# A change to a kernel

A Trainium2 kernel in raw Bass. Each change is traced through the code before it is run; then its result is given, and at the end why.

## The inputs

From the reference program:

~~~python
D_MODEL = 1024
BATCH = 1
SEQ = 256
DEPTH = 2
MLA_HEADS = 6
MLA_Q_RANK = 384
MLA_KV_RANK = 256
MLA_NOPE = 64
MLA_ROPE = 32
MLA_QK = MLA_NOPE + MLA_ROPE
MLA_V = 64
DIFF_HEADS = 4
DIFF_QK = 64
DIFF_V = 2 * DIFF_QK
GQA_HEADS = 6
GQA_KV_HEADS = 2
GQA_GROUP = GQA_HEADS // GQA_KV_HEADS
GQA_DIM = 64
GRID_W = 64
Q_BLOCK = 128
ROPE_THETA = 10000.0
EPS = 1e-6
FFN_HIDDEN = -(-(8 * D_MODEL) // (3 * 256)) * 256
IN_SIZES = [
    MLA_Q_RANK, MLA_KV_RANK, MLA_ROPE,
    DIFF_HEADS * 2 * DIFF_QK, DIFF_HEADS * 2 * DIFF_QK, DIFF_HEADS * DIFF_V,
    GQA_HEADS * GQA_DIM, GQA_KV_HEADS * GQA_DIM, GQA_KV_HEADS * GQA_DIM,
]
IN_WIDTH = sum(IN_SIZES)
IN_OFFSETS = [int(v) for v in np.cumsum(IN_SIZES)[:-1]]
MIX_WIDTH = MLA_HEADS * MLA_V + DIFF_HEADS * DIFF_V + GQA_HEADS * GQA_DIM
POOL_GROUPS = 4
POOL_WINDOWS = (2, 4, 8, 16)
POOL_WIDTH = 3 * D_MODEL // 8
POOL_GROUP_DIM = POOL_WIDTH // POOL_GROUPS
CONV_WIDTH = 3 * D_MODEL // 8
HEAD_DIM = 64
CONV_K = 3
def setup_inputs(seed=0):
    out = dict(first_inputs(seed))
    for name, value in second_inputs(seed + 1).items():
        if name != "x":
            out[name + "_2"] = value
    return out
def setup_inputs(seed=0):
    import zlib
    import numpy as np
    out = dict(_drawn_inputs(seed))
    spreads = {}
    factors = {'mla_q_norm': 8.0,
     'mla_kv_norm': 8.0,
     'mla_q_gain': 8.0,
     'mla_k_gain': 8.0,
     'diff_q_gain': 2.79,
     'diff_out_gain': 2.895,
     'gqa_q_gain': 8.0,
     'gqa_k_gain': 8.0,
     'norm_mix_pre_2': 3.499,
     'norm_mix_post_2': 5.174,
     'pool_scale_2': 4.071,
     'norm_mem_pre_2': 5.235,
     'norm_mem_post_2': 5.22,
     'norm_memkv_2': 3.581,
     'norm_ffn_pre_2': 3.696,
     'norm_ffn_post_2': 5.362}
    for name, (base, spread) in spreads.items():
        noise = np.random.default_rng([zlib.crc32(name.encode()), seed]).standard_normal(out[name].shape)
        drawn = base * np.exp(spread * noise) if base else spread * noise
        out[name] = __import__('jax').numpy.asarray(drawn.astype(out[name].dtype))
    for name, factor in factors.items():
        out[name] = (out[name] * factor).astype(out[name].dtype)
    return out
~~~

## The kernel

This version passes the check below. Parts that the changes do not touch are left out, as marked.

~~~python
import math
from contextlib import ExitStack
import numpy as np
import concourse.bass as bass
from concourse import mybir
F32 = mybir.dt.float32
F32R = mybir.dt.float32r
I32 = mybir.dt.int32
ALU = mybir.AluOpType
ACT = mybir.ActivationFunctionType
AX = mybir.AxisListType
P = 128
DM = 1024
T = 256
QT = T // P
DEPTH = 2
KD = DM // P
EPS = 1e-6
PAIR = 2 * T
MLA_H, MLA_QR, MLA_KVR, NOPE, ROPE, MLA_V = 6, 384, 256, 64, 32, 64
MLA_QK = NOPE + ROPE
DIF_H, DIF_D = 4, 64
DIF_V = 2 * DIF_D
GQA_H, GQA_KV, GQA_D = 6, 2, 64
# ... lines 25 to 38 left out
PG = CW // NP_
# ... lines 40 to 42 left out
DH, DHD = 4, 64
# ... lines 44 to 54 left out
BANKS = 3
# ... lines 56 to 59 left out
def turn(pairs):
# ... lines 61 to 65 left out
def constants():
    cols = {}
    def put(name, a):
        full = np.zeros((P, a.shape[1]), np.float32)
        full[: a.shape[0]] = a
        cols[name] = full
    pos = np.arange(T)
# ... lines 73 to 79 stand in the diff
        for i in range(ROT // 2):
            inv[h * DHD + i] = inv[h * DHD + ROT // 2 + i] = freq[i]
    put("inv_freq", inv)
    def tables(name, parts, size):
        c, s, pairs = np.ones((size, T), np.float32), np.zeros((size, T), np.float32), []
# ... lines 85 to 107 left out
    at, n = {}, 0
    for k, a in cols.items():
        at[k] = (n, n + a.shape[1])
        n += a.shape[1]
    return at, np.ascontiguousarray(np.concatenate(list(cols.values()), 1))
class Stream:
    def __init__(self):
        self.blocks, self.used = [], []
    def add(self, source, row, rows, cols):
# ... lines 117 to 119 left out
        place = (len(self.used) - 1, self.used[-1], rows, width)
# ... lines 121 to 131 left out
        for source, row, cols, (c, o, rows, width) in self.blocks:
# ... lines 133 to 138 left out
    def __init__(self, name, stream, source, operand, cols, rows, feature=True, cut=False, slot=0, part=None):
# ... lines 140 to 147 left out
def first_jobs(stream):
# ... lines 149 to 153 left out
    full = even(KD)
# ... lines 155 to 188 left out
def second_jobs(stream):
# ... lines 190 to 194 left out
    full = even(KD)
# ... lines 196 to 244 left out
    at, n = {}, 0
    for name, c in gain_columns(block):
        at[name] = n
# ... lines 248 to 250 left out
    at, n = gain_places(block)
# ... lines 252 to 271 left out
class Signals:
    def __init__(self, ctx, nc, known, before=None, layers=1):
        self.ctx, self.nc, self.known, self.before, self.layers = ctx, nc, known or {}, before, layers
# ... lines 275 to 280 left out
    def mark(self, what, key=0):
        keys = self.marks.setdefault(what, [])
        assert key not in keys, (what, key)
        keys.append(key)
        self.last[self.writing] = what, key
        return self.sem(what), 1
    def own(self, layer):
        return self.at(layer, *self.last[self.writing])
    def previous(self, layer, what):
        return self.sem(what), layer * len(self.known.get(what, "?")) + self.start(what)
# ... lines 291 to 295 left out
    def at(self, layer, what, key=0):
        keys = self.known.get(what, [key])
        return self.sem(what), layer * len(keys) + keys.index(key) + 1 + self.start(what)
    def a_layer_before(self, layer, what, key=0):
        keys = self.known.get(what, [key])
        return self.sem(what), (layer - 1) * len(keys) + keys.index(key) + 1 + self.start(what)
# ... lines 302 to 305 left out
def transformer(nc, known, stream_a, jobs_a, stream_b, jobs_b, const_at,
                x_in, mem_in, pos_in, w_a, w_b, gains_a, gains_b, consts, out):
    ctx = ExitStack()
    with ctx:
# ... lines 310 to 316 left out
        def place(name, cols, dt=F32, at=None):
            cols = (cols,) if isinstance(cols, int) else cols
            n = math.prod(cols)
            if at is None:
                at = cursor[0]
                cursor[0] += -(-n // 8) * 8
            assert at + n <= end, (name, at + n, end)
            t = nc.alloc_sbuf_tensor_at(name, [P, *cols], dt, offset=base + 4 * at)
            return t
# ... lines 326 to 328 left out
            def place(self, name, cols, dt=F32):
                cols = (cols,) if isinstance(cols, int) else cols
                t = place(name, cols, dt, self.at)
                self.at += -(-math.prod(cols) // 8) * 8
                return t
# ... lines 334 to 337 left out
        Y = place("y", (KD, T))
        SQ = place("squares", (KD, T))
# ... lines 340 to 350 stand in the diff
        ROW = place("row", 64)
        _, na = gain_places(0)
# ... lines 353 to 357 left out
        K0 = const_at["cos_mla"][0]
        CM = place("const", K0)
# ... lines 360 to 366 stand in the diff
            a, b = const_at[name]
            return CB[:, a - KB[0]:b - KB[0]]
# ... lines 369 to 435 left out
        bank = [ctx.enter_context(nc.psum_tensor(f"bank{i}", [P, PAIR], F32)) for i in range(BANKS)]
# ... lines 437 to 442 left out
        arrived = {0: [ctx.enter_context(nc.semaphore(f"a_arrived{i}")) for i in range(RAW)],
                   1: [ctx.enter_context(nc.semaphore(f"b_arrived{i}")) for i in range(RAW)]}
        loaded = {n: ctx.enter_context(nc.semaphore(f"loaded_{n}"))
# ... lines 446 to 449 left out
        class Plan:
# ... lines 451 to 456 left out
            def bank(self, name):
                return bank[self.uses[name] % BANKS]
# ... lines 459 to 464 left out
        def split_hi(pl, act, l, upto):
            s = pl.s
            while pl.hi_next < min(upto + 1, pl.stream.chunks):
                c = pl.hi_next
                n = pl.stream.used[c]
                act.wait_ge(*arrival(pl.number, l, c))
                if c < SPLIT:
                    act.wait_ge(*s.last_user(l, "split_free", c, SPLIT))
                else:
                    act.wait_ge(*s.at(l, "split_free", c - SPLIT))
                nc.scalar.activation(whi[c % SPLIT][:, 0:n], raw[c % RAW][:, 0:n], ACT.Copy).then_inc(*s.mark("weights_hi", c))
                pl.hi_next += 1
# ... lines 477 to 581 left out
        def vector_wide(pl, dve, l, name, dst):
            s = pl.s
            dve.wait_ge(*s.at(l, "filled", name))
# ... lines 585 to 596 stand in the diff
                if ready:
                    if tag == "n1":
                        act.wait_ge(*s.a_layer_before(l, *ready(k)))
# ... lines 600 to 614 stand in the diff
            branch = {"p1": "out", "p2": "mo", "p3": "down"}.get(tag)
            return ("y_sq", f"{branch}{pair}") if branch else ("norm_sq", (tag, pair))
        def pool_norm(pl, pool, l, tag):
            s, sq = pl.s, squares_of(tag)
            pool.wait_ge(*s.at(l, *square_mark(tag, 0)))
            pairs = pool_pairs(pl, tag)
            for n in range(1, pairs):
# ... lines 622 to 624 left out
                nc.gpsimd.tensor_tensor(sq[:, 0:2, :], sq[:, 0:2, :], sq[:, 2 * n:2 * n + 2, :], ALU.add).then_inc(*s.mark("sq_pairs", (tag, n)))
            pool.wait_ge(*s.at(l, "sq_pairs", (tag, pairs - 1)))
            nc.gpsimd.tensor_tensor(sq[:, 0, :], sq[:, 0, :], sq[:, 1, :], ALU.add).then_inc(*s.mark("sq_first", tag))
        def pool_pairs(pl, tag):
# ... lines 629 to 636 stand in the diff
            if pool_pairs(pl, tag) == 2:
                nc.vector.tensor_tensor(sq[:, 6:8, :], sq[:, 4:6, :], sq[:, 6:8, :], ALU.add).then_inc(*s.mark("sq_last_pairs", tag))
                dve.wait_ge(*s.at(l, "sq_last_pairs", tag))
            nc.vector.tensor_tensor(sq[:, 6, :], sq[:, 6, :], sq[:, 7, :], ALU.add).then_inc(*s.mark("sq_last", tag))
            dve.wait_ge(*s.at(l, "sq_last", tag))
            dve.wait_ge(*s.at(l, "sq_first", tag))
            nc.vector.tensor_tensor(sq[:, 0, :], sq[:, 0, :], sq[:, 6, :], ALU.add).then_inc(*s.mark("sq_sum", tag))
        def tensor_norm(pl, pe, l, tag):
            s = pl.s
# ... lines 646 to 652 stand in the diff
            ps = start_use(pl, pe, l, f"{tag}_factor")
            pe.wait_ge(*s.at(l, "norm_factor", tag))
            for n in range(parts * QT):
                ins = nc.tensor.matmul(ps[:, n * P:(n + 1) * P], NFACT[:, 2 * n:2 * n + 1].to_broadcast([P, P]), ident, start=True, stop=True)
# ... lines 657 to 674 left out
        eps_col = ROW[:, 63:64]
# ... lines 676 to 717 left out
        def tensor_values(pl, pe, l, h, u):
            s, un = pl.s, h.units[u]
            pe.wait_ge(*s.at(l, "head_probs_t", u))
            o, rows = un["out"]
# ... lines 722 to 760 left out
        def scalar_exp(pl, act, l, h, n):
# ... lines 762 to 771 left out
            for m in range(QT):
                ins = nc.scalar.activation(h.probs[n % 2][:, m, :], score_bank[n % 2][:, m * T:(m + 1) * T], ACT.Exp,
                                           scale=1.0 if f is None else f[:, m:m + 1],
                                           bias=ROW[:, r + m:r + m + 1], accum_out=ROW[:, r + 2 + m:r + 3 + m])
# ... lines 776 to 813 left out
        order_a = [("norm", "n1"), ("spread", "n1")]
# ... lines 815 to 818 left out
        before, before2 = "dq1", "dq0"
        for j in steps:
# ... lines 821 to 823 left out
            if before2 in ("dk0", "dk1", "g1", "uk0", "uk1", "uk2"):
                order_a.append(("spread_keys", before2))
            before, before2 = j, before
        order_a += [("turn", "uk2")] if ("turn", "uk2") not in order_a else []
        order_a += [("lambda", 0), ("map", -1), ("spread_keys", "uk2")]
        between = {9: [("dif_sum", 0), ("job", "uv0"), ("job", "uv1")], 10: [("dif_spread", 0)], 11: [("dif_out", 0)],
# ... lines 830 to 840 stand in the diff
            if name == "kr":
                return ("kr_sq", 0)
# ... lines 843 to 855 left out
        def qk_place(name):
            return next((i,) + q[1:] for i, q in enumerate(qk_jobs) if q[0] == name)
# ... lines 858 to 878 stand in the diff
            "x": (XH, XL, lambda k: ("norm_lo", ("n1", k))), "x2": (XH, XL, lambda k: ("norm_lo", ("n2", k))),
            "cq": (MH, ML, lambda k: ("latent_lo", k)),
# ... lines 881 to 891 left out
        def gqa_head(h):
            kv, half = h // (GQA_H // GQA_KV), h % 2
# ... lines 894 to 898 left out
        def mla_head(h):
            half = h % 2
# ... lines 901 to 911 left out
        def tensor_a(pe, l):
# ... lines 913 to 916 left out
            for kind, name in order_a:
# ... lines 918 to 920 left out
                    tensor_spread(pl, pe, l, name, 2 if name == "latent" else 1)
                elif kind == "spread_keys":
                    i, _, fam, rows = qk_place(name)
                    ps = start_use(pl, pe, l, f"{name}_factor")
                    pe.wait_ge(*s.at(l, "qk_factor", name))
# ... lines 926 to 931 left out
                elif kind == "lambda":
                    ps = start_use(pl, pe, l, "lam_sum")
                    pe.wait_ge(*s.at(l, "lam_prod"))
                    nc.tensor.matmul(ps[:, 0:2], ones[0:DIF_D, :], ROW[0:DIF_D, 40:42], start=True, stop=True).then_inc(*s.mark("filled", "lam_sum"))
# ... lines 936 to 939 left out
                elif kind == "latent":
                    ps = start_use(pl, pe, l, "latent_sum")
                    pe.wait_ge(*s.at(l, "latent_sq", "ckv"))
# ... lines 943 to 954 stand in the diff
                    ps = start_use(pl, pe, l, f"{name}_sum")
                    for n in range(4):
                        ins = nc.tensor.matmul(ps[:, 2 * n:2 * n + 2], sq_of(at)[0:rows, n * P:(n + 1) * P], heads_of, start=True, stop=True)
                    ins.then_inc(*s.mark("filled", f"{name}_sum"))
                    ps = start_use(pl, pe, l, f"{name}_turn")
                    nc.tensor.matmul(ps[0:rows, :], const_a("turn_" + fam)[0:rows, 0:rows],
                                     QK[0:rows, at:at + 2, :].rearrange("p a n -> p (a n)"),
                                     start=True, stop=True).then_inc(*s.mark("filled", f"{name}_turn"))
                elif kind == "map":
                    tensor_map(pl, pe, l, heads_a, name)
                elif kind == "dif_sum":
# ... lines 966 to 972 stand in the diff
                    pe.wait_ge(*s.at(l, "dif_factor"))
                    for j in range(2):
                        ps = start_use(pl, pe, l, f"dif_factor{j}")
# ... lines 976 to 978 left out
                        ins.then_inc(*s.mark("filled", f"dif_factor{j}"))
# ... lines 980 to 984 left out
        def out_a_hi(pl, act, l, u):
            s, h = pl.s, heads_a
            o, rows = h.units[u]["out"]
            ps = h.outs[o % 2]
            if u < 4:
                act.wait_ge(*s.at(l, "head_heads", u))
                nc.scalar.activation(Y[:, u, :], ps[:, 0:T], ACT.Copy, scale=DOUT).then_inc(*s.mark("dif_raw", u))
                nc.scalar.activation(SQ[:, u, :], ps[:, 0:T], ACT.Square).then_inc(*s.mark("dif_sq", u))
# ... lines 993 to 1006 left out
        def scalar_a(act, l):
# ... lines 1008 to 1010 left out
            for kind, name in order_a:
# ... lines 1012 to 1021 left out
                elif kind == "spread":
                    scalar_norm_out(pl, act, l, name, XH)
# ... lines 1024 to 1031 stand in the diff
                        continue
                    ps = pl.bank(name)
                    if name in ("cq0", "cq1", "ckv"):
# ... lines 1035 to 1037 left out
                        if name == "cq0":
                            act.wait_ge(*s.at(l, "norm_lo", ("n1", KD - 1)))
                        nc.scalar.activation(CC[:, a:b, :], src, ACT.Copy).then_inc(*s.mark("latent_raw", name))
                        nc.scalar.activation(Y[:, a:b, :], src, ACT.Square).then_inc(*s.mark("latent_sq", name))
                    elif name == "kr":
                        act.wait_ge(*s.at(l, "filled", name))
                        src = ps[NOPE:MLA_QK, 0:T].rearrange("p (a n) -> p a n", a=1)
                        nc.scalar.activation(QK[NOPE:MLA_QK, 18:24, :], src.to_broadcast([ROPE, 6, T]), ACT.Copy,
                                             scale=gain_a("mla_k_gain")[NOPE:MLA_QK, :]).then_inc(*s.mark("kr_raw"))
                        nc.scalar.activation(KRQ[NOPE:MLA_QK, :, :], src, ACT.Square).then_inc(*s.mark("kr_sq"))
                    elif name in [q[0] for q in qk_jobs]:
                        _, at, fam, rows = next(q for q in qk_jobs if q[0] == name)
                        act.wait_ge(*s.at(l, "filled", name))
                        i = [q[0] for q in qk_jobs].index(name)
                        if i >= 2:
                            act.wait_ge(*s.at(l, "filled", f"{qk_jobs[i - 2][0]}_sum"))
# ... lines 1054 to 1069 left out
                    elif name.startswith("gate"):
# ... lines 1071 to 1073 left out
                            act.wait_ge(*s.at(l, "gated", f"gate{i - 1}"))
                        nc.scalar.activation(TG[:, :], ps[:, :], ACT.Tanh, scale=0.5).then_inc(*s.mark("tanh", i))
                    elif name.startswith("up"):
# ... lines 1077 to 1093 stand in the diff
                        for half in range(2):
                            ins = nc.scalar.activation(KS[half * 64:half * 64 + 64, kv, :], QK[kv * 64:kv * 64 + 64, 11, :], ACT.Copy)
# ... lines 1096 to 1105 stand in the diff
                        act.wait_ge(*s.at(l, "filled", "uv1"))
                        nc.scalar.activation(MH[:, 2 * j:2 * j + 2, :], Y[:, 2 * j:2 * j + 2, :], ACT.Copy).then_inc(*s.mark("dif_hi", j))
            split_hi(pl, act, l, stream_a.chunks)
# ... lines 1109 to 1111 left out
        def vector_a(dve, l):
# ... lines 1113 to 1124 left out
            for kind, name in order_a:
# ... lines 1126 to 1146 left out
                elif kind == "job":
# ... lines 1148 to 1163 left out
                    elif name.startswith("up"):
                        i = int(name[2:])
                        dve.wait_ge(*s.at(l, "tanh", i))
                        nc.vector.scalar_tensor_tensor(out=hid(i), in0=two(TG[:, :]), scalar=1.0, in1=two(pl.bank(f"gate{i}")[:, :]),
                                                       op0=ALU.add, op1=ALU.mult).then_inc(*s.mark("gated", f"gate{i}"))
# ... lines 1169 to 1172 left out
                        dve.wait_ge(*s.at(l, "hidden_hi", i))
                        for t in range(2):
# ... lines 1175 to 1182 stand in the diff
                    cos = const_a("cos_" + fam)[0:rows, :].rearrange("p (a n) -> p a n", a=1).to_broadcast([rows, 2, T])
                    sin = const_a("sin_" + fam)[0:rows, :].rearrange("p (a n) -> p a n", a=1).to_broadcast([rows, 2, T])
                    dve.wait_ge(*s.own(l))
                    dve.wait_ge(*s.at(l, "qk_raw", name))
                    dve.wait_ge(*s.at(l, "filled", f"{name}_turn"))
# ... lines 1188 to 1195 stand in the diff
                    i, at, fam, rows = qk_place(name)
                    dve.wait_ge(*s.at(l, "qk_sum", name))
                    dve.wait_ge(*s.at(l, "filled", f"{name}_factor"))
                    f = pl.bank(f"{name}_factor")
                    if name == "g1":
                        ins = nc.vector.tensor_tensor(QK[:, 11, :], QK[:, 11, :], f[:, T:PAIR], ALU.mult)
                    else:
                        q = QK[0:rows, at:at + 2, :]
                        ins = nc.vector.tensor_tensor(q, q, two(f[0:rows, :]), ALU.mult)
                    ins.then_inc(*s.mark("qk_rope", name))
                elif kind == "map":
                    vector_map(pl, dve, l, heads_a, name)
# ... lines 1208 to 1215 stand in the diff
                        dve.wait_ge(*s.at(l, "dif_raw", 2 * j + 1))
                        nc.vector.tensor_tensor(Y[:, 2 * j:2 * j + 2, :], Y[:, 2 * j:2 * j + 2, :],
                                                two(pl.bank(f"dif_factor{j}")[:, :]), ALU.mult).then_inc(*s.mark("dif_n", j))
# ... lines 1219 to 1227 left out
        order_b = [("norm", "n1"), ("spread", "n1")]
# ... lines 1229 to 1245 left out
        for i in range(4):
            order_b += [("job", f"ma{i}")] + ([("merge", i - 1)] if i else []) + [("job", f"mb{i}"), ("job", f"mc{i}")]
        order_b.append(("merge", 3))
        order_b += [("job", "out0"), ("squares", "mem"), ("job", "out1"), ("adds", "mem"), ("job", "out2"), ("norm", "mem"),
# ... lines 1250 to 1259 stand in the diff
        def free_b(name):
            if name in QK_B:
# ... lines 1262 to 1283 left out
                return ("hidden", int(name[2:]))
            raise KeyError(name)
# ... lines 1286 to 1292 stand in the diff
                uses_b.append((name, free_b(name)))
            elif kind == "turn":
                uses_b.append((f"{name}_turn", ("qk_t2", name)))
        plan_b = Plan(1, B, stream_b, jobs_b, uses_b, {
# ... lines 1297 to 1338 left out
        def tensor_dil_values(pe, l, i):
# ... lines 1340 to 1347 left out
            rows = slice((h % 2) * DHD, (h % 2 + 1) * DHD)
# ... lines 1349 to 1402 left out
        def tensor_b(pe, l):
# ... lines 1404 to 1406 left out
            for kind, name in order_b:
# ... lines 1408 to 1415 left out
                elif kind == "turn":
# ... lines 1417 to 1419 left out
                    nc.tensor.matmul(ps[:, :], const_b("turn_dil"), QKB[:, at:at + 2, :].rearrange("p a n -> p (a n)"),
                                     start=True, stop=True).then_inc(*s.mark("filled", f"{name}_turn"))
# ... lines 1422 to 1432 left out
        def scalar_y(pl, act, l, name):
# ... lines 1434 to 1438 left out
            nc.scalar.activation(SQ[:, 2 * i:2 * i + 2, :], two(ps[:, :]), ACT.Square).then_inc(*s.mark("y_sq", name))
            for k in range(2):
                ins = nc.scalar.activation(Y[:, 2 * i + k, :], ps[:, k * T:(k + 1) * T], ACT.Copy, scale=gain_b(g, 2 * i + k))
            ins.then_inc(*s.mark("y_scaled", name))
# ... lines 1443 to 1451 left out
        def scalar_b(act, l):
            B.writing = "scalar"
            pl, s = plan_b, B
            pl.hi_next = 0
            for kind, name in order_b:
# ... lines 1457 to 1472 stand in the diff
                    act.wait_ge(*s.at(l, "merged", name))
                    nc.scalar.activation(XH[:, 2 * name:2 * name + 2, :], T_of(name), ACT.Copy, scale=0.5).then_inc(*s.mark("merged_hi", name))
# ... lines 1475 to 1481 stand in the diff
                    scalar_squares(pl, act, l, name, X, lambda k: ("x_new", ("p1", k // 2)))
                elif kind == "spread":
                    if name[0] != "p":
                        scalar_norm_out(pl, act, l, name, MNH if name == "mem" else XH)
                elif kind == "job":
# ... lines 1487 to 1509 left out
                    elif name.startswith("pool"):
# ... lines 1511 to 1513 left out
                        for t in range(2):
                            ins = nc.scalar.activation(PIN[0:PG, 2 * j + t, PAD:], ps[0:PG, t * T:(t + 1) * T], ACT.Copy,
                                                       scale=gain_b("pool_scale_2", 2 * j + t, PG))
# ... lines 1517 to 1519 left out
                    elif name.startswith("gate"):
# ... lines 1521 to 1524 left out
                        nc.scalar.activation(GT[:, 2 * i:2 * i + 2, :], two(ps[:, :]), ACT.Tanh, scale=0.5).then_inc(*s.mark("gate", i))
                    elif name.startswith("out") or name.startswith("mo") or name.startswith("down"):
                        scalar_y(pl, act, l, name)
                    elif name.startswith("mk") or name.startswith("mq"):
# ... lines 1529 to 1531 left out
                        nc.scalar.activation(dst[:, 2 * i:2 * i + 2, :], two(ps[:, :]), ACT.Copy, scale=sc).then_inc(*s.mark("mem_qk", name))
                    elif name.startswith("ua"):
# ... lines 1534 to 1537 left out
                        for t in range(2):
                            ins = nc.scalar.activation(CV2[:, t * T:(t + 1) * T], ps[:, t * T:(t + 1) * T], ACT.Copy,
                                                       scale=gain_b("conv_ffn_w_2", 3 * (2 * i + t) + 2))
                        ins.then_inc(*s.mark("tap2", i))
                    elif name.startswith("ub"):
                        i = int(name[2:])
                        act.wait_ge(*s.at(l, "convolved", i))
                        nc.scalar.activation(TG2[:, :], CV2[:, :], ACT.Tanh, scale=0.5).then_inc(*s.mark("tanh", i))
# ... lines 1546 to 1568 left out
        def vector_post(pl, dve, l, tag):
            s = pl.s
            dve.wait_ge(*s.at(l, "filled", f"{tag}_factor"))
            factor = pl.bank(f"{tag}_factor")[:, 0:T].rearrange("p (a n) -> p a n", a=1).to_broadcast([P, 2, T])
            pairs = KD // 2
            for i in range(pairs + 1):
                if i < pairs:
                    y = Y[:, 2 * i:2 * i + 2, :]
                    nc.vector.tensor_tensor(y, y, factor, ALU.mult).then_inc(*s.mark("norm_n", (tag, i)))
                if i:
                    dve.wait_ge(*s.at(l, "norm_n", (tag, i - 1)))
                    x = X[:, 2 * i - 2:2 * i, :]
                    nc.vector.tensor_tensor(x, x, Y[:, 2 * i - 2:2 * i, :], ALU.add).then_inc(*s.mark("x_new", (tag, i - 1)))
        def vector_b(dve, l):
# ... lines 1583 to 1738 left out
        def vector_conv(dve, l):
# ... lines 1740 to 1743 left out
            for back in (1, 2):
                dve.wait_ge(*s.at(l, "conv_tap2" if back == 1 else "conv_tap1", KC - 1))
                for t in range(KC):
                    c = CONV[:, t, back:]
                    nc.vector.scalar_tensor_tensor(out=c, in0=ZB[:, t, 0:T - back], scalar=gain_b("conv_b_w_2", 3 * t + 2 - back), in1=c,
                                                   op0=ALU.mult, op1=ALU.add).then_inc(*s.mark("conv_tap1" if back == 1 else "conv_tap0", t))
# ... lines 1750 to 1753 left out
        def _(sp):
            sp.dma_start(POS[:, :], pos_in.to_broadcast([P, T])).then_inc(loaded["pos"], 16)
            sp.dma_start(CM[:, :], consts[:, 0:K0]).then_inc(loaded["const"], 16)
            sp.dma_start(X[:, :, :], x_in).then_inc(loaded["x"], 16)
            sp.dma_start(GA[:, :, :], gains_a).then_inc(loaded["gains_a"], 16)
            sp.dma_start(CA[:, :], consts[:, KA[0]:KA[1]]).then_inc(loaded["const_a"], 16)
            sp.dma_start(CB[:, :], consts[:, KB[0]:KB[1]]).then_inc(loaded["const_b"], 16)
            sp.dma_start(GB[:, :, :], gains_b).then_inc(loaded["gains_b"], 16)
# ... lines 1762 to 1774 left out
            sp.wait_ge(*B.at(DEPTH - 1, "x_new", ("p3", 1)))
            sp.dma_start(out[:, 0:KD // 2, :], X[:, 0:KD // 2, :]).then_inc(loaded["out"], 16)
            sp.wait_ge(*B.at(DEPTH - 1, "x_new", ("p3", 3)))
            sp.dma_start(out[:, KD // 2:, :], X[:, KD // 2:, :]).then_inc(loaded["out_rest"], 16)
            sp.wait_ge(loaded["out"], 16)
            sp.wait_ge(loaded["out_rest"], 16)
        def vector_angles(dve):
            dve.wait_ge(loaded["const"], 16)
            dve.wait_ge(loaded["pos"], 16)
            nc.vector.tensor_copy(ANG[:, :], POS[:, :]).then_inc(*O.mark("angle", 0))
            dve.wait_ge(*O.at(0, "angle", 0))
            nc.vector.tensor_scalar(ANG[:, :], ANG[:, :], const("inv_freq"), None, ALU.mult).then_inc(*O.mark("angle", 1))
# ... lines 1787 to 1790 left out
            nc.vector.tensor_scalar(TURNS[:, :], TURNS[:, :], near, None, ALU.add).then_inc(*O.mark("turns", 1))
            dve.wait_ge(*O.at(0, "turns", 1))
            nc.vector.tensor_scalar(TURNS[:, :], TURNS[:, :], -near, None, ALU.add).then_inc(*O.mark("turns", 2))
# ... lines 1794 to 1806 left out
            nc.vector.tensor_scalar(TURNS[:, :], ANG[:, :], -1.0, None, ALU.mult).then_inc(*O.mark("abs", 0))
            dve.wait_ge(*O.at(0, "abs", 0))
# ... lines 1809 to 1824 stand in the diff
                pool_layer(plan_b, pool, l, order_b)
        @block.vector
        def _(dve):
            nc.vector.memset(eps_col, EPS).then_inc(*O.mark("eps"))
# ... lines 1829 to 1831 left out
            for n in ("x", "gains_a", "const_a"):
                dve.wait_ge(loaded[n], 16)
            with dve.Fori(0, DEPTH) as l:
                vector_a(dve, l)
            dve.wait_ge(loaded["gains_b"], 16)
            dve.wait_ge(loaded["const_b"], 16)
# ... lines 1838 to 1841 left out
        def _(act):
# ... lines 1843 to 1847 left out
            for n in ("x", "gains_a"):
                act.wait_ge(loaded[n], 16)
# ... lines 1850 to 1854 left out
        def _(pe):
            for n in ("const", "const_a"):
                pe.wait_ge(loaded[n], 16)
# ... lines 1858 to 1860 left out
            pe.wait_ge(loaded["const_b"], 16)
# ... lines 1862 to 1864 left out
def kernel(**inputs):
# ... lines 1866 to 1880 left out
    for _ in range(2):
        nc = _bacc.Bacc("TRN2", target_bir_lowering=False, num_devices=1)
        args = [nc.dram_tensor(f"in_{n}", v.shape, mybir.dt.from_np(v.dtype), kind="ExternalInput").ap() for n, v in arrays.items()]
        args.append(nc.dram_tensor("out", (P, KD, T), F32, kind="ExternalOutput").ap())
# ... lines 1885 to 1888 left out
~~~

## The check

Each version is built for the chip and then run in the instruction-level simulator with its race detector on. The run must end, and the outputs must be finite and agree with the reference within bounds. A version can fail by a data race, a semaphore race, a deadlock, NaN or inf, wrong values, a read of memory that it has not written, or a refusal by the build. The simulator fills memory that was never written with NaN and refuses most reads of bytes that still belong to an earlier tile.

## Change 1, to the kernel above

~~~diff
--- before.py
+++ after.py
@@ -73,7 +73,10 @@
     put("ident", np.eye(P, dtype=np.float32))
     put("ones", np.ones((P, P), np.float32))
     half = np.arange(P) // DIF_D
-    put("half_sums", (half[:, None] == np.arange(2)[None, :]).astype(np.float32))
+    put("half_means", (half[:, None] == np.arange(2)[None, :]).astype(np.float32) / np.float32(DIF_D))
+    put("minus_half", np.full((P, 16), -0.5, np.float32))
+    for n in (DM, MLA_QR, MLA_KVR, DIF_V, MLA_QK):
+        put(f"mean_{n}", np.full((P, 2), 1.0, np.float32) / np.float32(n))
     inv = np.zeros((P, 1), np.float32)
     freq = (np.float32(500000.0) ** (-np.arange(0, ROT, 2, dtype=np.float32) / np.float32(ROT))).astype(np.float32)
     for h in range(2):
@@ -340,11 +343,11 @@
         XH = place("x_hi", (KD, T), F32R)
         XL = place("x_lo", (KD, T), F32R)
         PART = place("merge_part", PAIR)
-        NROOT = place("norm_root", 8)
+        NMEAN = place("norm_mean", 8)
         NFACT = place("norm_factor", 8)
-        HROOT = place("head_root", (12, 8))
+        HMEAN = place("head_mean", (12, 8))
         HFACT = place("head_factor", (12, 8))
-        OROOT = place("dif_root", 16)
+        OMEAN = place("dif_mean", 16)
         OFACT = place("dif_factor", 16)
         T1 = place("t1", PAIR)
         T2 = place("t2", PAIR)
@@ -360,7 +363,7 @@
         def const(name):
             a, b = const_at[name]
             return CM[:, a:b]
-        ident, ones, half_sums = const("ident"), const("ones"), const("half_sums")
+        ident, ones, half_means = const("ident"), const("ones"), const("half_means")
         KB = (const_at["turn_dil"][0], consts.shape[1])
         CB = place("const_b", KB[1] - KB[0])
         def const_b(name):
@@ -585,12 +588,10 @@
             for m in range(QT):
                 ins = nc.vector.tensor_copy(dst[:, m, 0:PAIR], score_bank[m][:, :])
             ins.then_inc(*s.mark("values", name))
-        def load_root_table(tag):
-            n = 52 + ("o", "mem", "mo", "down", "latent").index(tag)
-            nc.scalar.activation(ROW[:, n:n + 1], eps_col, ACT.Sqrt)
         def scalar_norm(pl, act, l, tag, src, ready):
             scalar_squares(pl, act, l, tag, src, ready)
-            scalar_root(pl, act, l, tag)
+            if tag == "n1":
+                split_hi(pl, act, l, 1)
         def scalar_squares(pl, act, l, tag, src, ready):
             s = pl.s
             for k in range(0, KD, 2):
@@ -600,15 +601,6 @@
                     elif ready(k):
                         act.wait_ge(*s.at(l, *ready(k)))
                     nc.scalar.activation(squares_of(tag)[:, k:k + 2, :], src[:, k:k + 2, :], ACT.Square).then_inc(*s.mark("norm_sq", (tag, k // 2)))
-        def scalar_root(pl, act, l, tag):
-            s = pl.s
-            if tag == "n1":
-                split_hi(pl, act, l, 0)
-            act.wait_ge(*s.at(l, "filled", f"{tag}_sum"))
-            nc.scalar.activation(NROOT[:, 0:4], pl.bank(f"{tag}_sum")[:, 0:4], ACT.Sqrt, scale=1.0 / DM, bias=eps_col)\
-              .then_inc(*s.mark("norm_root", tag))
-            if tag == "n1":
-                split_hi(pl, act, l, 1)
         def squares_of(tag):
             return MSQ if tag == "mem" else SQ
         def square_mark(tag, pair):
@@ -629,8 +621,8 @@
             return 2 if pl.number == 1 and tag in ("n2", "n3") else 3
         def vector_norm_sum(pl, dve, l, tag):
             s = pl.s
-            dve.wait_ge(*s.at(l, "norm_root", tag))
-            nc.vector.reciprocal(NFACT[:, 0:4], NROOT[:, 0:4]).then_inc(*s.mark("norm_factor", tag))
+            dve.wait_ge(*s.at(l, "filled", f"{tag}_sum"))
+            nc.vector.tensor_scalar(NMEAN[:, 0:4], pl.bank(f"{tag}_sum")[:, 0:4], EPS, None, ALU.add).then_inc(*s.mark("norm_mean", tag))
         def vector_adds(pl, dve, l, tag):
             s, sq = pl.s, squares_of(tag)
             dve.wait_ge(*s.at(l, *square_mark(tag, 3)))
@@ -646,7 +638,7 @@
             ps = start_use(pl, pe, l, f"{tag}_sum")
             pe.wait_ge(*s.at(l, "sq_sum", tag))
             for m in range(QT):
-                ins = nc.tensor.matmul(ps[:, 2 * m:2 * m + 2], squares_of(tag)[:, 0, m * P:(m + 1) * P], ones[:, 0:2], start=True, stop=True)
+                ins = nc.tensor.matmul(ps[:, 2 * m:2 * m + 2], squares_of(tag)[:, 0, m * P:(m + 1) * P], const(f"mean_{DM}"), start=True, stop=True)
             ins.then_inc(*s.mark("filled", f"{tag}_sum"))
         def tensor_spread(pl, pe, l, tag, parts=1):
             s = pl.s
@@ -830,11 +822,11 @@
                    16: [("job", "part0")], 18: [("job", "part1")], 19: [("job", "part2")]}
         for i in range(2 * DIF_H + GQA_H + MLA_H + 2):
             order_a += [("map", i)] + between.get(i, [])
-        order_a += [("root_table", "o")] + [("job", f"o{i}") for i in range(4)]
+        order_a += [("job", f"o{i}") for i in range(4)]
         order_a += [("norm", "n2"), ("spread", "n2")]
         for i in range(KF // 2):
             order_a += [("job", f"gate{i}"), ("job", f"up{i}")]
-        order_a += [("root_table", "down")] + [("job", f"down{i}") for i in range(4)]
+        order_a += [("job", f"down{i}") for i in range(4)]
         def free_a(name):
             if name in ("cq0", "cq1", "ckv"):
                 return ("latent_sq", name)
@@ -858,21 +850,21 @@
         uses_a = []
         for kind, name in order_a:
             if kind == "norm":
-                uses_a.append((f"{name}_sum", ("norm_root", name)))
+                uses_a.append((f"{name}_sum", ("norm_mean", name)))
             elif kind == "spread":
                 uses_a.append((f"{name}_factor", ("latent_n", 4) if name == "latent" else ("norm_n", (name, KD - 1))))
             elif kind == "job" and jobs_a[name].part != "rest" and name not in WIDE:
                 uses_a.append((name, free_a(name)))
             elif kind == "latent":
-                uses_a.append(("latent_sum", ("norm_root", "latent")))
+                uses_a.append(("latent_sum", ("norm_mean", "latent")))
             elif kind == "turn":
-                uses_a += [(f"{name}_sum", ("qk_root", name)), (f"{name}_turn", ("qk_t2", name))]
+                uses_a += [(f"{name}_sum", ("qk_mean", name)), (f"{name}_turn", ("qk_t2", name))]
             elif kind == "spread_keys":
                 uses_a.append((f"{name}_factor", ("qk_rope", name)))
             elif kind == "lambda":
                 uses_a.append(("lam_sum", ("lam_exp", 0)))
             elif kind == "dif_sum":
-                uses_a.append(("dif_sum", ("dif_root", 0)))
+                uses_a.append(("dif_sum", ("dif_mean", 0)))
             elif kind == "dif_spread":
                 uses_a += [("dif_factor0", ("dif_n", 0)), ("dif_factor1", ("dif_n", 1))]
         plan_a = Plan(0, A, stream_a, jobs_a, uses_a, {
@@ -943,12 +935,12 @@
                     for n, (a, b) in enumerate(((0, 3), (3, 5))):
                         for m in range(QT):
                             for k in range(a, b):
-                                ins = nc.tensor.matmul(ps[:, 4 * n + 2 * m:4 * n + 2 * m + 2], Y[:, k, m * P:(m + 1) * P], ones[:, 0:2],
+                                ins = nc.tensor.matmul(ps[:, 4 * n + 2 * m:4 * n + 2 * m + 2], Y[:, k, m * P:(m + 1) * P], const(f"mean_{(MLA_QR, MLA_KVR)[n]}"),
                                                        start=(k == a), stop=(k == b - 1))
                     ins.then_inc(*s.mark("filled", "latent_sum"))
                 elif kind == "turn":
                     _, at, fam, rows = next(q for q in qk_jobs if q[0] == name)
-                    heads_of = ones[0:rows, 0:2] if fam == "mla" else half_sums
+                    heads_of = const(f"mean_{MLA_QK}")[0:rows, :] if fam == "mla" else half_means
                     pe.wait_ge(*s.at(l, "qk_sq", name))
                     if fam == "mla" and at >= 18:
                         pe.wait_ge(*s.at(l, "kr_sq"))
@@ -966,7 +958,7 @@
                     ps = start_use(pl, pe, l, "dif_sum")
                     pe.wait_ge(*s.at(l, "dif_sq", DIF_H - 1))
                     for o in range(DIF_H * QT):
-                        ins = nc.tensor.matmul(ps[:, 2 * o:2 * o + 2], SQ[:, o // QT, (o % QT) * P:(o % QT + 1) * P], ones[:, 0:2],
+                        ins = nc.tensor.matmul(ps[:, 2 * o:2 * o + 2], SQ[:, o // QT, (o % QT) * P:(o % QT + 1) * P], const(f"mean_{DIF_V}"),
                                                start=True, stop=True)
                     ins.then_inc(*s.mark("filled", "dif_sum"))
                 elif kind == "dif_spread":
@@ -1024,8 +1016,6 @@
                 if kind == "lambda":
                     act.wait_ge(*s.at(l, "filled", "lam_sum"))
                     nc.scalar.activation(ROW[:, 42:44], pl.bank("lam_sum")[:, 0:2], ACT.Exp).then_inc(*s.mark("lam_exp"))
-                if kind == "root_table":
-                    load_root_table(name)
                 if kind == "job":
                     split_hi(pl, act, l, pl.last_chunk(name) + 2)
                     if name in WIDE:
@@ -1077,17 +1067,6 @@
                         i = int(name[2:])
                         act.wait_ge(*s.at(l, "hidden", i))
                         nc.scalar.activation(HH[:, 2 * i:2 * i + 2, :], hid(i), ACT.Copy).then_inc(*s.mark("hidden_hi", i))
-                elif kind == "latent":
-                    load_root_table("latent")
-                    act.wait_ge(*s.at(l, "filled", "latent_sum"))
-                    nc.scalar.activation(NROOT[:, 0:4], pl.bank("latent_sum")[:, 0:4], ACT.Sqrt, scale=1.0 / MLA_QR, bias=eps_col)
-                    nc.scalar.activation(NROOT[:, 4:8], pl.bank("latent_sum")[:, 4:8], ACT.Sqrt, scale=1.0 / MLA_KVR, bias=eps_col)\
-                      .then_inc(*s.mark("norm_root", "latent"))
-                elif kind == "turn":
-                    i, at, fam, rows = qk_place(name)
-                    act.wait_ge(*s.at(l, "filled", f"{name}_sum"))
-                    nc.scalar.activation(HROOT[:, i, :], pl.bank(f"{name}_sum")[:, 0:8], ACT.Sqrt,
-                                         scale=1.0 / (MLA_QK if fam == "mla" else 64), bias=eps_col).then_inc(*s.mark("qk_root", name))
                 elif kind == "spread_keys" and name == "g1":
                     act.wait_ge(*s.at(l, "qk_rope", name))
                     for kv in range(2):
@@ -1096,10 +1075,6 @@
                     ins.then_inc(*s.mark("keys_both"))
                 elif kind == "map":
                     scalar_map(pl, act, l, heads_a, name, out_a_hi)
-                elif kind == "dif_sum":
-                    act.wait_ge(*s.at(l, "filled", "dif_sum"))
-                    nc.scalar.activation(OROOT[:, :], pl.bank("dif_sum")[:, 0:16], ACT.Sqrt, scale=1.0 / DIF_V, bias=eps_col)\
-                      .then_inc(*s.mark("dif_root"))
                 elif kind == "dif_out":
                     for j in range(2):
                         act.wait_ge(*s.at(l, "dif_n", j))
@@ -1175,8 +1150,9 @@
                             nc.vector.tensor_tensor(HL[:, 2 * i + t, :], hid(i)[:, t, :], HH[:, 2 * i + t, :].bitcast(F32), ALU.subtract)\
                               .then_inc(*s.mark("hidden_lo", 2 * i + t))
                 elif kind == "latent":
-                    dve.wait_ge(*s.at(l, "norm_root", "latent"))
-                    nc.vector.reciprocal(NFACT[:, 0:8], NROOT[:, 0:8]).then_inc(*s.mark("norm_factor", "latent"))
+                    dve.wait_ge(*s.at(l, "filled", "latent_sum"))
+                    nc.vector.tensor_scalar(NMEAN[:, 0:8], pl.bank("latent_sum")[:, 0:8], EPS, None, ALU.add)\
+                      .then_inc(*s.mark("norm_mean", "latent"))
                 elif kind == "turn":
                     i, at, fam, rows = qk_place(name)
                     q = QK[0:rows, at:at + 2, :]
@@ -1188,8 +1164,9 @@
                     nc.vector.tensor_tensor(q, q, cos, ALU.mult).then_inc(*s.mark("qk_t1", name))
                     nc.vector.tensor_tensor(two(T2[0:rows, :]), two(pl.bank(f"{name}_turn")[0:rows, :]), sin, ALU.mult)\
                       .then_inc(*s.mark("qk_t2", name))
-                    dve.wait_ge(*s.at(l, "qk_root", name))
-                    nc.vector.reciprocal(HFACT[:, i, :], HROOT[:, i, :]).then_inc(*s.mark("qk_factor", name))
+                    dve.wait_ge(*s.at(l, "filled", f"{name}_sum"))
+                    nc.vector.tensor_scalar(HMEAN[:, i, :], pl.bank(f"{name}_sum")[:, 0:8], EPS, None, ALU.add)\
+                      .then_inc(*s.mark("qk_mean", name))
                     dve.wait_ge(*s.at(l, "qk_t2", name))
                     nc.vector.tensor_tensor(q, q, two(T2[0:rows, :]), ALU.add).then_inc(*s.mark("qk_sum", name))
                 elif kind == "spread_keys":
@@ -1208,8 +1185,8 @@
                     if heads_a.closed(name - 2) is not None:
                         out_a_lo(pl, dve, l, heads_a.closed(name - 2))
                 elif kind == "dif_sum":
-                    dve.wait_ge(*s.at(l, "dif_root"))
-                    nc.vector.reciprocal(OFACT[:, :], OROOT[:, :]).then_inc(*s.mark("dif_factor"))
+                    dve.wait_ge(*s.at(l, "filled", "dif_sum"))
+                    nc.vector.tensor_scalar(OMEAN[:, :], pl.bank("dif_sum")[:, 0:16], EPS, None, ALU.add).then_inc(*s.mark("dif_mean"))
                 elif kind == "dif_spread":
                     for j in range(2):
                         dve.wait_ge(*s.at(l, "filled", f"dif_factor{j}"))
@@ -1250,10 +1227,10 @@
                     ("spread", "mem"), ("job", "out3"), ("job", "mk0"), ("norm", "p1"), ("spread", "p1"), ("split", "mk1"),
                     ("squares", "n2"), ("job", "mk1"), ("adds", "n2"), ("job", "mv"), ("norm", "n2"), ("spread", "n2"),
                     ("job", "mq0"), ("job", "mq1")] + [("map", i) for i in range(-1, MEM_H + 2)]
-        order_b += [("root_table", "mo")] + [("job", f"mo{i}") for i in range(4)] + [("norm", "p2"), ("spread", "p2"), ("norm", "n3"), ("spread", "n3")]
+        order_b += [("job", f"mo{i}") for i in range(4)] + [("norm", "p2"), ("spread", "p2"), ("norm", "n3"), ("spread", "n3")]
         for i in range(KF2 // 2):
             order_b += [("job", f"ua{i}"), ("job", f"ub{i}")]
-        order_b += [("root_table", "down")] + [("job", f"down{i}") for i in range(4)] + [("norm", "p3"), ("spread", "p3")]
+        order_b += [("job", f"down{i}") for i in range(4)] + [("norm", "p3"), ("spread", "p3")]
         QK_B = [j for i in range(3) for j in (f"q{i}", f"k{i}")]
         def qk_at(name):
             return (0 if name[0] == "q" else 6) + 2 * int(name[1])
@@ -1286,7 +1263,7 @@
         uses_b = []
         for kind, name in order_b:
             if kind == "norm":
-                uses_b.append((f"{name}_sum", ("norm_root", name)))
+                uses_b.append((f"{name}_sum", ("norm_mean", name)))
             elif kind == "spread":
                 uses_b.append((f"{name}_factor", ("norm_n", (name, KD // 2 - 1 if name[0] == "p" else KD - 1))))
             elif kind == "job" and name not in WIDE:
@@ -1457,16 +1434,8 @@
                 if kind == "norm":
                     if name == "n1":
                         scalar_norm(pl, act, l, name, X, lambda k: ("x_new", ("p3", k // 2)))
-                    elif name == "mem":
-                        scalar_root(pl, act, l, name)
-                    elif name == "n2":
-                        scalar_root(pl, act, l, name)
                     elif name == "n3":
                         scalar_norm(pl, act, l, name, X, lambda k: ("x_new", ("p2", k // 2)))
-                    else:
-                        scalar_norm(pl, act, l, name, Y, None)
-                elif kind == "root_table":
-                    load_root_table(name)
                 elif kind == "split":
                     split_hi(pl, act, l, pl.last_chunk(name) + 2)
                 elif kind == "merge":
@@ -1475,7 +1444,6 @@
                     if name == 3:
                         act.dma_start(MR[:, :, :], mem_in).then_inc(loaded["mem"], 16)
                 elif kind == "squares" and name == "mem":
-                    load_root_table(name)
                     act.wait_ge(loaded["mem"], l * 16 + 16)
                     scalar_squares(pl, act, l, name, MR, lambda k: None)
                 elif kind == "squares":
@@ -1809,16 +1777,31 @@
             nc.vector.tensor_tensor(TURNS[:, :], TURNS[:, :], ANG[:, :], ALU.max).then_inc(*O.mark("abs", 1))
             dve.wait_ge(*O.at(0, "abs", 1))
             nc.vector.tensor_scalar(TURNS[:, :], TURNS[:, :], -1.0, PI / 2.0, ALU.mult, ALU.add).then_inc(*O.mark("from_top"))
+        def inverse_root(pool, pl, l, out, mean, done, key):
+            s = pl.s
+            pool.wait_ge(*s.at(l, *mean[1]))
+            n = out.shape[-1]
+            nc.gpsimd.tensor_tensor(out, mean[0], const("minus_half")[:, 0:n], ALU.pow).then_inc(*s.mark(done, key))
         def pool_layer(pl, pool, l, order):
             pl.s.writing = "pool"
             pl.pool_next = 0
             for kind, name in order:
                 if kind == "squares" or kind == "norm" and ("squares", name) not in order:
                     pool_norm(pl, pool, l, name)
+                if kind == "norm":
+                    inverse_root(pool, pl, l, NFACT[:, 0:4], (NMEAN[:, 0:4], ("norm_mean", name)), "norm_factor", name)
+                elif kind == "latent":
+                    inverse_root(pool, pl, l, NFACT[:, 0:8], (NMEAN[:, 0:8], ("norm_mean", "latent")), "norm_factor", "latent")
+                elif kind == "turn" and pl.number == 0:
+                    i = qk_place(name)[0]
+                    inverse_root(pool, pl, l, HFACT[:, i, :], (HMEAN[:, i, :], ("qk_mean", name)), "qk_factor", name)
+                elif kind == "dif_sum":
+                    inverse_root(pool, pl, l, OFACT[:, :], (OMEAN[:, :], ("dif_mean", 0)), "dif_factor", 0)
                 elif kind == "job":
                     pool_lo(pl, pool, l, pl.last_chunk(name) + 2)
         @block.gpsimd
         def _(pool):
+            pool.wait_ge(loaded["const"], 16)
             with pool.Fori(0, DEPTH) as l:
                 pool_layer(plan_a, pool, l, order_a)
             with pool.Fori(0, DEPTH) as l:
~~~

### Trace

1. The diff, in order.
 - Constants: `half_sums` becomes `half_means` (1/64); new `minus_half` [128,16] and `mean_1024`, `mean_384`, `mean_256`, `mean_128`, `mean_96`, each [128,2].
 - NROOT, HROOT and OROOT become NMEAN, HMEAN and OMEAN, at the same sizes.
 - ACT loses `load_root_table`, `scalar_root` and the Sqrt steps of latent, turn and dif_sum; `split_hi(…, 1)` moves after the squares.
 - DVE loses its reciprocals and instead reads the sum banks from PSUM, adds EPS, and marks `norm_mean`, `qk_mean`, `dif_mean`.
 - PE's sum matmuls use the mean columns as moving operand.
 - `uses_a` and `uses_b` name the new free marks.
 - `root_table` entries leave both orders.
 - Pool waits for `loaded["const"]` and computes `pow(mean, -0.5)` into NFACT, HFACT, OFACT, marking `norm_factor`, `qk_factor`, `dif_factor`.

2. Arithmetic. The old value was 1/sqrt(sum/n + eps). The new one is (sum·(1/n) + eps)^-0.5.
 - Latent: n=0 takes k 0..2 with `mean_384`, n=1 takes k 3..4 with `mean_256`, matching the old scales.
 - MLA turn: `mean_96[0:96, :]` against `sq_of(at)[0:96]`, so K=96 on both sides and two equal columns, as `ones[0:rows, 0:2]` gave.
 - The other families use `half_means` with 1/64, the old `else 64`.
 - dif uses 1/128 over 8 pairs of columns, 16 in all, equal to OMEAN's width.
 The values agree up to rounding.

3. Constants and space. The five numbers 1024, 384, 256, 128, 96 differ, so no name is put twice. The new `put` calls stand before the tables, so they fall below `const_at["cos_mla"][0]` and land in CM through `consts[:, 0:K0]`. Growth is 16 + 10 = 26 columns, 104 bytes a partition before rounding to 8 words. The total cannot be formed from the printed lines. PE already waits for `const`; Pool now does with `pool.wait_ge(loaded["const"], 16)` before its first loop.

4. Operands. DVE's `tensor_scalar` has one PSUM input and an SBUF output, which the Trainium skill's PSUM page allows. Pool's `tensor_tensor` touches only NMEAN/HMEAN/OMEAN, `minus_half` and the FACT tiles, all SBUF, so the no-PSUM rule for that engine holds. Shapes: NFACT[:, 0:4] with 4 columns, latent 8, HFACT[:, i, :] 8, OFACT 16 with `minus_half` 16. Whether `pow` is accepted in a Pool `tensor_tensor` the Trainium skill does not say; this stays a risk.

5. PSUM banks. Can PE refill a sum bank while DVE reads it? `start_use` takes its release from the uses list, now `("norm_mean", name)`, `("qk_mean", name)`, `("dif_mean", 0)`, each marked on the very instruction that reads the bank. `norm_mean` for latent carries key "latent", as its entry asks. `dif_mean` is marked with default key 0. In a turn, DVE reads the turn bank (`qk_t2`) and then the sum bank (`qk_mean`), both before anything that needs PE again. No bank is left unguarded or held in a cycle.

6. Mean and factor buffers. NMEAN at n1 is written by DVE, Pool reads after `norm_mean`, PE reads NFACT after `norm_factor`. For latent, DVE writes NMEAN after `filled latent_sum`. PE issued that after the n1 spread, which had waited on Pool's read, so both the overwrite of NMEAN and Pool's overwrite of NFACT are ordered. The same chain serves mem to p1 in block b: `spread mem` precedes `norm p1` on PE. HMEAN has a row per job, so reuse is a layer away.

7. HFACT is now written by Pool, but is it read elsewhere than at `qk_factor`'s visible waits? `scalar_exp` uses a per-partition scale `f`; its definition and waits are left out. Old DVE order would have covered such a read through `qk_sum`; that cover is gone if HFACT is `f`. What remains: PE's `spread_keys` waits `s.at(l, "qk_factor", name)`, a count on one semaphore incremented by Pool in order, so waiting for a key covers every earlier turn. `("map", -1)` comes after all spreads but uk2's, and `("map", 0)` after that too. A reader that waits for scores from PE therefore follows those factors, provided query turns precede the late key turns, whose order list is left out.

8. Removed ACT waits. `filled {tag}_sum` is gone. What later ACT write relied on it?
 - After p1: `squares n2` waits `x_new ("p1", …)`, which DVE gives after `filled p1_factor`, which PE issued after reading SQ for p1_sum. Covered.
 - After p2: n3's squares wait `x_new ("p2", …)`. After p3: n1 of the next layer waits `x_new ("p3", …)`.
 - latent_sum read Y; ACT's next Y writes are `dif_raw`, after maps that follow on PE.
 - turn: SQ reuse has its own `act.wait_ge(... "filled", f"{qk_jobs[i - 2][0]}_sum")`.
 - dif_sum read SQ; `dif_out` waits `dif_n`, which follows `dif_factor`.
 The dropped `scalar_norm(…, Y, None)` for the p tags issued no squares: `if ready:` guards them, and the y squares come from `scalar_y`.

9. Deadlock. Pool now stops at a turn until `qk_mean`, before the `pool_lo` of later jobs. Does the mean need those later jobs? It needs DVE and PE at the same place of `order_a`, and ACT's squares from an earlier job. By then Pool has gone through `last_chunk + 2` of every earlier job, so as far as Pool splits them PE has its weights and the raw slots that earlier ACT jobs need are handed back.
 In block b, `norm mem` comes after `adds mem`; Pool did `pool_norm` at `squares mem`, DVE gave `sq_sum` at the adds, PE fills `mem_sum`, DVE marks, Pool proceeds. For p1 Pool runs `pool_norm` first, then the inverse root, so `sq_first` precedes the wait. At n1 `split_hi(…, 1)` simply runs earlier and needs chunks 0 and 1 and last-layer releases. No cycle appears.

10. Semaphore keys. `norm_mean` is marked only by DVE; `norm_factor`, `qk_factor` and `dif_factor` only by Pool, with `pl.s.writing = "pool"` set at the layer's head. DVE's `s.own(l)` now resolves to its own latest mark, such as `norm_mean` or `qk_sum`. `pl.number == 0` keeps block b's turns out of `qk_place`. Each count has one writer.

11. Weighing. Nothing printed breaks. The riskiest new access is HFACT written by Pool and read beyond PE; it is closed, as far as shown, by `pe.wait_ge(*s.at(l, "qk_factor", name))` ahead of the maps. The remaining doubts are `pow` on Pool and the hidden readers. The forecast is a pass.

Verdict before the run: it passes the check (chance of passing: 75 in 100).

### Result

The version failed with a data race.

~~~text
RaceCondition: Single-core race (core 0)
READ(y_63) without proper synchronization with prior op WRITE(y_63) which is Activation instruction #674, but this READ is only synchronized with Activation instructions through #673.
Prior Instruction I-6348 : ACT Activation out=[dt.float32@y_63_set+1536:[[2048, 128], [1, 256]]] in=[dt.float32@bank2_set:[[512, 128], [1, 256]], 0, dt.float32@layer_gains_b_80_set+43:[[135, 128], [1, 1]], 0] func=ActivationFunctionType.Copy 
Current Instruction I-4012 : DVE TensorTensor out=[dt.float32@y_63_set+1536:[[2048, 128], [1, 512]]] in=[dt.float32@y_63_set+1536:[[2048, 128], [1, 512]], dt.float32@bank1_set:[[512, 128], [0, 2], [1, 256]]] op=AluOpType.mult  update:S[norm_n]++1
~~~

## Trying a fix

The prior instruction, Activation #674 (I-6348), copies bank2 into `y_63` at offset 1536, scaled by a gain of block b: `Y[:, 6, :]` in `scalar_y`, pair 3. I-4012 is the DVE multiply of `Y[:, 6:8, :]` in `vector_post`, updating `norm_n`. DVE waits only for `filled` of the factor. That chain reaches ACT through `y_sq`, marked on the Square just before the two copies, hence #673. Formerly `scalar_root` ran its Sqrt after the copies, and `norm_root` carried them to DVE; the change removed it. `vector_post` has to wait for `y_scaled` of the branch's last pair; earlier pairs precede that Square. This one wait serves p1, p2 and p3. Elsewhere `latent_raw` and `kr_raw` precede the squares waited for, and `qk_raw` and `dif_raw` are awaited directly.

~~~diff
--- before.py
+++ after.py
@@ -1537,4 +1537,5 @@
         def vector_post(pl, dve, l, tag):
             s = pl.s
+            dve.wait_ge(*s.at(l, "y_scaled", square_mark(tag, KD // 2 - 1)[1]))
             dve.wait_ge(*s.at(l, "filled", f"{tag}_factor"))
             factor = pl.bank(f"{tag}_factor")[:, 0:T].rearrange("p (a n) -> p a n", a=1).to_broadcast([P, 2, T])
~~~

`square_mark` gives `out3`, `mo3` or `down3`, the keys under which `scalar_y` marks `y_scaled` on the second copy, so both writes of pair 3 precede the multiply. The semaphore exists already, ACT is its visible writer, and the copies need nothing from this DVE step, so neither a new count nor a cycle appears. The remaining risk is another access in left-out lines that leaned on a removed Sqrt, such as a reader of HFACT, or `pow` rounding. Chance of passing: 82 in 100.

The patched version passed the check.

The run confirms that waiting for `y_scaled` of the last pair removes the race; the patched version was not run on a chip. The patch cures the fault and keeps the change whole. Because the wait stands before the loop, the multiplies of pairs 0 to 2 also wait for pair 3's copies, as they did through `norm_root` before the change. "DVE waits only for `filled` of the factor" is too narrow: DVE also waits for its own `norm_n`.

## Why change 1 failed

Engines are ordered only through semaphores, as the message shows and the Trainium skill states. A mark on one instruction proves nothing about later ones on that engine. Before the change the Sqrt in `scalar_root`, later on ACT, carried the copies to DVE. The chip lacks this order too. Several hops through other engines separate the accesses, and whether wrong data would appear there was not tried.

The trace in hindsight. Step 8 went wrong. It asked which later ACT writes relied on the dropped `filled {tag}_sum` waits, but not which other engines relied on the dropped marks. It passed the p tags with "issued no squares" and "the y squares come from `scalar_y`". Yet that branch also called `scalar_root`, whose `norm_root` DVE waited for.

`scalar_y` and `vector_post` were both printed. Tracing the factor wait back, as step 9 did for deadlock, would have ended one instruction short of the first copy.

Step 11's "Nothing printed breaks" is therefore false, and its riskiest access, HFACT, was the wrong place. The arithmetic in step 2, the bank guards in step 5 and the 26 columns in step 3 stand, and the patched version passes with them unchanged.

To carry over. When a step is moved off an engine, list what its completion mark proved about earlier instructions of that engine, and for each later access on another engine that leaned on it, trace the new wait chain back to the last write of the data it touches, and for a write also to the last reads of what it overwrites. A chain that reaches only an earlier neighbouring instruction, here the Square before the copies, is not enough.
